# A change to a kernel

A Trainium2 kernel in raw Bass. Each change is traced through the code before it is run; then its result is given, and at the end why.

## The inputs

From the reference program:

~~~python
D_MODEL = 1024
BATCH = 1
SEQ = 256
DEPTH = 2
N_MIXERS = 4
GRID_W = 64
CONV_K = 5
NORM_EPS = 1e-6
GDN_HEADS = 8
GDN_DK = 128
GDN_DV = 128
GDN_CHUNK = 64
GDN_QK = GDN_HEADS * GDN_DK
GDN_V = GDN_HEADS * GDN_DV
GDN_CONV_CH = 2 * GDN_QK + GDN_V
GDN_IN = GDN_CONV_CH + GDN_V + 4 * GDN_HEADS
SSD_INNER = 2 * D_MODEL
SSD_HEADDIM = 64
SSD_HEADS = SSD_INNER // SSD_HEADDIM
SSD_GROUPS = 4
SSD_STATE = 128
SSD_CHUNK = 64
SSD_BC = SSD_GROUPS * SSD_STATE
SSD_CONV_CH = SSD_INNER + 2 * SSD_BC
SSD_IN = SSD_INNER + SSD_CONV_CH + 2 * SSD_HEADS
SWA_HEADS = 16
SWA_KV_HEADS = 4
SWA_HEADDIM = 64
SWA_WINDOW = 128
SWA_IN = (SWA_HEADS + 2 * SWA_KV_HEADS) * SWA_HEADDIM
SWA_OUT = SWA_HEADS * SWA_HEADDIM
ROPE_THETA = 10000.0
NA_HEADS = 16
NA_HEADDIM = 64
NA_ROWS = 8
NA_COLS = 16
NA_WIDTH = NA_HEADS * NA_HEADDIM
NA_IN = 3 * NA_WIDTH
PEER_HEADS = 8
PEER_NKEYS = 128
PEER_EXPERTS = PEER_NKEYS * PEER_NKEYS
PEER_QDIM = 256
PEER_HALF = PEER_QDIM // 2
PEER_TOPK = 16
~~~

The reference program's inputs, by name, type and shape:

~~~text
x: float32 [1, 256, 1024]
norm_mix: float32 [2, 1024]
norm_ffn: float32 [2, 1024]
norm_final: float32 [1024]
gdn_w_in: float32 [1, 1024, 4128]
gdn_conv: float32 [1, 5, 3072]
gdn_a_log: float32 [1, 2, 8]
gdn_dt_bias: float32 [1, 2, 8]
gdn_norm: float32 [1, 128]
gdn_w_out: float32 [1, 1024, 1024]
ssd_w_in: float32 [1, 1024, 5184]
ssd_conv: float32 [1, 5, 3072]
ssd_conv_b: float32 [1, 3072]
ssd_a_log: float32 [1, 2, 32]
ssd_dt_bias: float32 [1, 2, 32]
ssd_d: float32 [1, 32]
ssd_norm: float32 [1, 2048]
ssd_w_out: float32 [1, 2048, 1024]
swa_w_in: float32 [0, 1024, 1536]
swa_sink: float32 [0, 16]
swa_w_out: float32 [0, 1024, 1024]
na_w_in: float32 [0, 1024, 3072]
na_rpb: float32 [0, 16, 15, 31]
na_w_out: float32 [0, 1024, 1024]
peer_w_q: float32 [2, 1024, 2048]
peer_keys: float32 [2, 8, 2, 128, 128]
peer_u: float32 [2, 16384, 1024]
peer_v: float32 [2, 16384, 1024]
~~~

## The kernel

This version passes the check below. Parts that the changes do not touch are left out, as marked.

~~~python
from contextlib import ExitStack
import numpy as np
import concourse.bass as bass
from concourse import mybir
F32 = mybir.dt.float32
F32R = mybir.dt.float32r
U32 = mybir.dt.uint32
ALU = mybir.AluOpType
ACT = mybir.ActivationFunctionType
AX = mybir.AxisListType
P = 128
D = 1024
KD = D // P
T = 256
NT = T // P
EPS = 1e-6
TAPS = 5
GH = 8
GC = 3 * GH
GSYS = 2 * GH * NT
GPAIR = GH * NT
GB = GPAIR // 4
LEVELS = 7
SH = 32
SP_ = 64
SG = 4
SR = SH // SG
SI = SH * SP_
# ... lines 29 to 36 left out
EARLY = 56
EXP_AT, TURN_AT = 36, 48
CONV_BANKS = 3
# ... lines 40 to 46 stand in the diff
    order = []
    order += [(("gq", m), a["gdn_qkv"][m]) for m in range(GC)]
    for hf in range(2):
# ... lines 50 to 63 left out
def hybrid_encoder(nc, a, out):
    order, at, tables = weight_stream(a)
    ctx = ExitStack()
    with ctx:
# ... lines 68 to 71 left out
        PS = [ctx.enter_context(nc.psum_tensor(f"bank{i}", [P, 512], F32)) for i in range(8)]
        def cutter(tensor, size):
            at_column = [0]
            def take(*shape, dt=None):
                n = int(np.prod(shape))
                v = tensor[:, at_column[0]:at_column[0] + n]
                at_column[0] += n
                assert at_column[0] <= size, at_column
                if dt is not None:
                    v = v.bitcast(dt)
                if len(shape) > 1:
                    names = "abcd"[:len(shape)]
                    v = v.rearrange(f"p ({' '.join(names)}) -> p {' '.join(names)}", **dict(zip(names, shape)))
                return v
# ... lines 86 to 89 left out
        def flat(v, names):
            return v.rearrange(f"p {names} -> p ({names})")
# ... lines 92 to 97 left out
        p_ag = [sb("p_ag_" + s, [P, 2, T], F32R) for s in ("hi", "lo")]
        const = sb("const", [P, C_ALL, P])
# ... lines 100 to 105 left out
        ident = const[:, C_EYE, :]
        upper = const[:, C_UPI, :]
        lower = const[:, C_LOI, :]
        ones = const[:, C_ONE, :]
        iota = const[:, C_IOTA, :]
# ... lines 111 to 115 left out
        g_tiny = cutter(g_scratch, 512)
        g_ss, g_ms, g_root, g_inv, g_new, g_rstd = (g_tiny(NT, 2 * GH) for _ in range(6))
        g_conv = tiny(GC, TAPS)
# ... lines 119 to 125 stand in the diff
        g_lg = take(T)
        take = cutter(arena, P * T)
        g_feat = take(GC, T)
        g_tok = take(NT, GC, P)
        g_siluz = take(NT, D)
        g_AT = take(GSYS, P)
        g_T = take(GSYS, P)
        g_TT = take(GSYS, P)
        g_Y = take(GSYS, P)
# ... lines 135 to 141 stand in the diff
        g_Af = g_AT[:, GPAIR:2 * GPAIR, :]
        g_X = g_T[:, 0:GPAIR, :]
        g_XT = g_T[:, GPAIR:2 * GPAIR, :]
        g_YM = g_Y[:, 0:GPAIR, :]
        def solved(d, h, c):
            return g_TT[:, 2 * (h * NT + c) + 1 - d, :]
        def newest(level, first, count=1):
            b = 1 << level
            v = g_TT[:, 2 * first:2 * (first + count), :]
# ... lines 151 to 153 left out
        def by_block(v, level):
            return v.rearrange("p s (q e c) -> p s q e c", e=2, c=1 << level)
        g_vn = g_T
        g_kS = g_Y[:, 0:16, :]
        g_S = g_Y[:, 16:32, :]
# ... lines 159 to 164 left out
        take = cutter(work, 2304)
# ... lines 166 to 172 left out
        s_ss, s_ms, s_root, s_inv, s_new, s_rstd = (tiny(NT, SG) for _ in range(6))
        take = cutter(arena, P * T)
# ... lines 175 to 177 left out
        s_y = take(NT, SI)
# ... lines 179 to 185 left out
        take = cutter(arena, P * T)
# ... lines 187 to 205 left out
        take = cutter(work, 2304)
        p_T = take(3, T)
        p_A = take(8, P)
        p_B = [flat(v[:, :, :], "s t").rearrange("p (s d) -> p s d", s=4) for v in p_ag]
# ... lines 210 to 219 stand in the diff
        landed = [sem(f"unit_landed{i}") for i in range(RING)]
        hi_ready, lo_ready = sem("hi_ready"), sem("lo_ready")
# ... lines 222 to 225 left out
        row_hi, row_lo, picks, n_hTlo, oT_lo, keys_loaded, s_wg_loaded = sem("row_hi"), sem("row_lo"), sem("picks"), sem("n_hT_lo"), sem("oT_lo"), sem("keys_loaded"), sem("s_wg_loaded")
        x_added = sem("x_added")
# ... lines 228 to 237 stand in the diff
        block = ctx.enter_context(nc.Block())
        @block.sync
# ... lines 240 to 270 left out
        def _(pe):
            def mm(o, w, r, first=True, last=True):
                return pe.matmul(o, w, r, start=first, stop=last)
# ... lines 274 to 315 left out
                                       lambda p: w_part[p][:, s, :], first, last_one)
                    last.then_inc(half_used, 1)
            def by_channel(name, bank, fresh=None):
                columns(PS[bank][:, 0:T], at[name], fresh=fresh)
# ... lines 320 to 328 stand in the diff
                return last
            def turn_logits(lg, n):
                for t in range(NT):
                    last = pe.transpose(PS[3][:, T + t * n:T + (t + 1) * n], lg[0:n, t * P:(t + 1) * P], ident[0:n, 0:n])
                return last
            def gdn():
                def turn_tok(gi):
                    pe.wait_ge(SEM["g_silued"], 2 * gi + 2)
                    if gi >= 3:
                        pe.wait_ge(SEM["g_toksb"], gi - 2)
                    for t in range(NT):
                        for e in range(2):
                            last = pe.transpose(PS[4 + gi % 3][:, (2 * t + e) * P:(2 * t + e + 1) * P],
                                                g_feat[:, 2 * gi + e, t * P:(t + 1) * P], ident)
                    last.then_inc(SEM["g_tokps"], 1)
# ... lines 344 to 370 left out
                for gi in range(GH):
                    pe.wait_ge(SEM["g_qk"], gi // 2 + 1)
                    if gi == 3:
                        pe.wait_ge(row_lo, 1)
                    if gi >= 4:
                        pe.wait_ge(SEM["g_backsb"], gi - 3)
                    for e in range(2):
                        for t in range(NT):
                            last = pe.transpose(PS[4 + gi % 4][:, (2 * e + t) * P:(2 * e + t + 1) * P],
                                                g_tok[:, t, 2 * gi + e, :], ident)
                    last.then_inc(SEM["g_backps"], 1)
                pe.wait_ge(picks, 2)
                pe.wait_ge(row_lo, 1)
                pe.wait_ge(SEM["g_conved"], GC)
# ... lines 385 to 397 stand in the diff
                        last = mm(PS[2 + h % 2][:, T + c * P:T + (c + 1) * P], kT, g_feat[:, h, c * P:(c + 1) * P])
                    last.then_inc(SEM["g_kq"], 1)
                    if h < KD // 2:
                        by_token(("gz", 1), 6, h, h + 1)
                def x_step(n):
# ... lines 403 to 406 left out
                    for e in range(4):
                        last = pe.transpose(PS[4 + n % 2][:, e * P:(e + 1) * P], g_XT[:, 4 * b + e, :], ident)
                    last.then_inc(SEM["g_Xps"], 1)
                def y_step(n):
# ... lines 411 to 417 stand in the diff
                        last = mm(PS[n % 2][:, e * P:(e + 1) * P], g_AP[:, 4 * b + e, :], g_X[:, 4 * b + e, :])
                    last.then_inc(SEM["g_Yps"], 1)
                def z_step(n):
                    level, b = divmod(n, GB)
                    pe.wait_ge(SEM["g_Y"], n - GB + 1)
                    if n - 2 >= GB:
                        pe.wait_ge(SEM["g_TT"], n - 2 + 1)
                    for e in range(4):
                        last = mm(PS[6 + n % 2][:, e * P:(e + 1) * P], g_YM[:, 4 * b + e, :], newest(level, 4 * b + e))
                    last.then_inc(SEM["g_Zps"], 1)
                pe.wait_ge(SEM["g_zraw"], 2 * NT)
                for n in range(GB, LEVELS * GB + 2):
                    if n < LEVELS * GB:
                        x_step(n)
                    if GB <= n - 1 < LEVELS * GB:
# ... lines 433 to 435 left out
                pe.wait_ge(SEM["g_TT"], LEVELS * GB)
# ... lines 437 to 459 left out
                for q4 in range(4):
# ... lines 461 to 463 left out
                        last = mm(PS[q4][:, e * P:(e + 1) * P], solved(d, h0 + e, 1 - d),
                                  g_vp[:, d * GH + h0 + e, :])
# ... lines 466 to 472 stand in the diff
                            o = PS[4 + 2 * c + hg][:, e * P:(e + 1) * P]
                            f, r = system(0, 4 * hg + e, c), system(1, 4 * hg + e, c)
                            mm(o, g_tok[:, c, 4 * hg + e, :], g_vn[:, f, :], True, False)
                            last = mm(o, g_PTb[:, 4 * hg + e, c, :], g_vn[:, r, :], False, True)
                        last.then_inc(SEM["g_Ops"], 1)
                for t in range(NT):
                    pe.wait_ge(o_ready, t + 1)
                    for b in range(4):
                        for kk in range(2):
                            last = pe.transpose(PS[b][:, (2 * kk + t) * P:(2 * kk + t + 1) * P],
                                                g_o[:, t * GH + 2 * b + kk, :], ident)
# ... lines 484 to 488 left out
            def ssd():
# ... lines 490 to 498 left out
                def decay_sums():
# ... lines 500 to 512 left out
                    mm(PS[7][0:SH, 3 * P:4 * P], s_da[:, 1, r], lower).then_inc(SEM["s_cum"], 1)
                for m in range(SC):
# ... lines 515 to 517 left out
                    if m == 1:
                        pe.wait_ge(SEM["s_wg_lo"], 1)
                        gate_logits(s_wgs, 2 * SH).then_inc(SEM["s_lg_ps"], 1)
                    if m == 2:
                        pe.wait_ge(SEM["s_lg_sb"], 1)
                        turn_logits(s_lg, 2 * SH).then_inc(SEM["s_gate_ps"], 1)
# ... lines 524 to 529 left out
                for g in range(SG):
                    if g == 1:
                        pe.wait_ge(row_lo, 2)
                    if g >= 2:
                        pe.wait_ge(SEM["s_cb"], g - 1)
                    for st in range(NT):
                        last = mm(PS[6 + g % 2][:, st * T:(st + 1) * T], s_feat[:, SX + g, st * P:(st + 1) * P],
                                  s_feat[:, SX + SG + g, :])
                    last.then_inc(SEM["s_cbps"], 1)
# ... lines 539 to 545 stand in the diff
                        pe.wait_ge(SEM["s_e"], h - 1)
# ... lines 547 to 553 stand in the diff
                    if h % 4 == 0 and q >= 2:
                        pe.wait_ge(SEM["s_y"], q - 1)
                    pe.wait_ge(SEM["s_m"], h + 1)
# ... lines 557 to 561 left out
                    last.then_inc(SEM["s_yps"], 1)
                def gate_half(h):
                    nb, q, kk = h // SR, h // 2 % (KD // 2), h % 2
                    k = 2 * q + kk
                    if k == 0:
                        pe.wait_ge(SEM["s_zraw" if nb else "s_cb"], 2 * nb if nb else SG)
# ... lines 568 to 621 left out
            def values(lyr, i, n, it=0, tiles=0, first=False, last_one=False):
                pe.wait_ge(SEM["p_ag"], it * tiles + (P * lyr + i + 1))
# ... lines 624 to 683 left out
        def _(dve):
# ... lines 685 to 691 left out
            def rows(v, n):
                return v.rearrange("p (o c) -> p o c", o=1).to_broadcast([v.shape[0], n, v.shape[1]])
# ... lines 694 to 699 left out
            def norm_stats(i):
                dve.wait_ge(n_sq, 2 * NT * (i + 1))
                dve.scalar_tensor_tensor(n_ms, n_ss[:, 0], EPS, n_ss[:, 1], ALU.add, ALU.add).then_inc(n_mean, 1)
# ... lines 703 to 708 left out
            def norm(i):
# ... lines 710 to 714 left out
                for k in range(KD):
                    if k % 2 == 0:
                        dve.wait_ge(n_hT, KD * i + k + 2)
                    dve.scalar_tensor_tensor(hT[1][:, k, :], PS[turned(i) + k // 2][:, (k % 2) * T:(k % 2 + 1) * T], norm_w[:, i, k:k + 1],
                                             hT[0][:, k, :].bitcast(F32), ALU.mult, ALU.subtract).then_inc(n_hTlo, 1)
            def rest_of_rows(i, heads, o):
                dve.wait_ge(row_hi, i + 1)
                dve.tensor_tensor(o, PS[7][0:heads, :], row[0][0:heads, :].bitcast(F32), ALU.subtract).then_inc(row_lo, 1)
            def rest_of_oT(base, gi):
                dve.wait_ge(oT_ready, base + gi + 1)
                b = gi % 4
                dve.tensor_tensor(hT[1][:, 2 * b:2 * b + 2, :], PS[b][:, :].rearrange("p (e t) -> p e t", e=2),
                                  hT[0][:, 2 * b:2 * b + 2, :].bitcast(F32), ALU.subtract).then_inc(oT_lo, 1)
# ... lines 728 to 730 left out
            def rest_of_half(n, hf, it=0, step=0):
                dve.wait_ge(hi_ready, it * step + (2 * n + hf + 1))
                s = (2 * n + hf) % SPLIT
                dve.tensor_tensor(w_part[1][:, s, :], ring[:, n % RING, hf * 512:(hf + 1) * 512],
                                  w_part[0][:, s, :].bitcast(F32), ALU.subtract).then_inc(lo_ready, 1)
            def residual(last_unit):
                for hf in range(2):
                    dve.wait_ge(half_used, 2 * last_unit + hf + 1)
# ... lines 739 to 744 stand in the diff
                for j in (0, 1, 3, 4):
                    s = j - TAPS // 2
                    lo, hi = max(0, -s), T - max(0, s)
                    o = acc[:, m % 4, lo:hi]
                    ins = dve.scalar_tensor_tensor(o, bank[:, lo + s:hi + s], taps[:, m, j:j + 1], o, ALU.mult, ALU.add)
# ... lines 750 to 753 left out
            def gdn():
                def gate_input():
                    dve.wait_ge(SEM["g_gate_ps"], 1)
                    logits = PS[3][:, T:T + 64].rearrange("p (t c) -> p t c", t=NT)
                    link(dve.tensor_tensor(g_z, logits[:, :, 0:16], rows(g_bias, NT), ALU.add))
                    link(dve.tensor_scalar(g_mx, g_z, 0.0, None, ALU.max))
                    dve.scalar_tensor_tensor(g_ab, g_mx, -2.0, g_z, ALU.mult, ALU.add).then_inc(SEM["g_gateb"], 1)
                def gate_output():
                    dve.wait_ge(SEM["g_gact"], 1)
                    link(dve.tensor_tensor(g_z, g_mx, g_ab, ALU.add))
                    dve.scalar_tensor_tensor(g_g, g_z, -1.0, rows(g_nega, NT), ALU.mult, ALU.mult).then_inc(SEM["g_gg"], 1)
                    dve.wait_ge(SEM["g_betas"], 1)
                    dve.tensor_scalar(g_beta, g_beta, 1.0, None, ALU.add).then_inc(SEM["g_beta_sum"], 1)
# ... lines 767 to 769 left out
                def tok_copy(gi):
                    dve.wait_ge(SEM["g_tokps"], gi + 1)
                    dve.tensor_copy(g_tok[:, :, 2 * gi:2 * gi + 2, :],
                                    PS[4 + gi % 3][:, :].rearrange("p (t e d) -> p t e d", t=NT, e=2)
                                    ).then_inc(SEM["g_toksb"], 1)
                for m in range(GC):
# ... lines 776 to 784 left out
                        gate_output()
                    if m == 10:
# ... lines 787 to 792 stand in the diff
                dve.wait_ge(SEM["g_sqsum"], GH)
                dve.tensor_scalar(g_ms, g_ss, 1.0, EPS, ALU.mult, ALU.add).then_inc(SEM["g_mean"], 1)
                dve.wait_ge(SEM["g_root"], 1)
                polish(g_ms, g_root, g_inv, g_new, g_rstd)
                tok_copy(11)
                dve.wait_ge(SEM["g_toksb"], 12)
                for j in range(4):
# ... lines 800 to 838 stand in the diff
                    level, b = divmod(n, GB)
                    dve.wait_ge(SEM["g_Yps"], n - GB + 1)
                    dve.tensor_tensor(g_YM[:, 4 * b:4 * b + 4, :], PS[n % 2][:, :].rearrange("p (s d) -> p s d", s=4),
                                      rows(levels[:, level, :], 4), ALU.mult).then_inc(SEM["g_Y"], 1)
                def extend(n):
                    level, b = divmod(n, GB)
                    v = newest(level, 4 * b, 4)
                    if level:
                        dve.wait_ge(SEM["g_Zps"], n - GB + 1)
                        change = PS[6 + n % 2][:, :].rearrange("p (s d) -> p s d", s=4)
                    else:
                        dve.wait_ge(SEM["g_mask"], n + 1)
                        change = g_mask[:, 4 * (n % 2):4 * (n % 2) + 4, :]
                    change = by_block(change, level)
                    if level in (0, LEVELS - 1):
                        last = dve.tensor_tensor(v, v, change, ALU.subtract)
                    else:
                        for e in range(2):
                            last = dve.tensor_tensor(v[:, :, :, e, :], v[:, :, :, e, :], change[:, :, :, e, :], ALU.subtract)
                    last.then_inc(SEM["g_TT"], 1)
# ... lines 859 to 861 left out
                for n in range(GB, LEVELS * GB + 1):
                    if n < LEVELS * GB:
# ... lines 864 to 869 left out
                def bank(i):
# ... lines 871 to 874 left out
                for q4 in range(4):
                    dve.wait_ge(SEM["g_U0"], q4 + 1)
                    dve.tensor_tensor(vn(q4, q4 // 2), bank(q4), quad(g_beta, q4, q4 // 2), ALU.mult).then_inc(SEM["g_vn0"], 1)
                for q4 in range(4):
# ... lines 879 to 883 left out
                    dve.tensor_tensor(vp, g_tok[:, c, 2 * GH + h0:2 * GH + h0 + 4, :], vp, ALU.subtract).then_inc(SEM["g_v1"], 1)
# ... lines 885 to 887 left out
                for q4 in range(4):
                    dve.wait_ge(SEM["g_U1"], q4 + 1)
                    dve.tensor_tensor(vn(q4, 1 - q4 // 2), bank(q4), quad(g_beta, q4, 1 - q4 // 2), ALU.mult).then_inc(SEM["g_vn1"], 1)
                dve.wait_ge(SEM["g_int"], 4)
                ss, ms, root, inv, new, rstd = (v[:, 0, :] for v in (g_ss, g_ms, g_root, g_inv, g_new, g_rstd))
                for t in range(NT):
                    for b in (2 * t, 2 * t + 1):
                        dve.wait_ge(SEM["g_Ops"], b + 1)
                        q = (1 - t) * GH + 4 * (b % 2)
                        dve.tensor_tensor(g_o[:, 4 * b:4 * b + 4, :], bank(4 + b), g_inter[:, q:q + 4, :], ALU.add).then_inc(SEM["g_O"], 1)
                    s = slice(t * GH, (t + 1) * GH)
                    dve.wait_ge(SEM["g_osum"], t + 1)
                    dve.tensor_scalar(ms[:, s], ss[:, s], 1.0 / P, EPS, ALU.mult, ALU.add).then_inc(SEM["g_omean"], 1)
# ... lines 901 to 905 left out
                    v = flat(g_o[:, s, :], "s d")
# ... lines 907 to 910 left out
            def ssd():
                def gate_input():
                    dve.wait_ge(SEM["s_gate_ps"], 1)
                    logits = PS[3][:, T:T + 128].rearrange("p (t c) -> p t c", t=NT)
                    link(dve.tensor_tensor(s_z, logits, rows(s_bias, NT), ALU.add))
                    link(dve.tensor_scalar(s_mx, s_z, 0.0, None, ALU.max))
                    dve.scalar_tensor_tensor(s_ab, s_mx, -2.0, s_z, ALU.mult, ALU.add).then_inc(SEM["s_gateb"], 1)
                def gate_output():
                    dve.wait_ge(SEM["s_gact"], 1)
# ... lines 920 to 930 stand in the diff
                                    PS[4 + gi % 3][:, :].rearrange("p (t w) -> p t w", t=NT)).then_inc(SEM["s_toksb"], 1)
                for m in range(SC):
# ... lines 933 to 935 left out
                    if m == 1:
                        dve.wait_ge(SEM["s_lg_ps"], 1)
                        dve.tensor_copy(s_lg[0:2 * SH, :], PS[3][0:2 * SH, 0:T]).then_inc(SEM["s_lg_sb"], 1)
# ... lines 939 to 942 left out
                    if m == 10:
                        dve.wait_ge(SEM["s_cum"], 1)
                        dve.tensor_copy(flat(s_ac, "t c"), PS[3][:, 0:128]).then_inc(SEM["s_cumsb"], 1)
# ... lines 946 to 949 left out
                dve.wait_ge(SEM["s_logdt"], 1)
                dve.wait_ge(SEM["s_cumsb"], 1)
                dve.tensor_tensor(s_nac, s_nac, s_ac, ALU.subtract).then_inc(SEM["s_nac"], 1)
                for g in range(SG):
                    dve.wait_ge(SEM["s_cbps"], g + 1)
                    v = PS[6 + g % 2][:, :].rearrange("p (q i) -> p q i", i=P)
                    dve.tensor_copy(s_CB[:, g, :, 0, :], v[:, 0:4:3, :])
                    dve.tensor_copy(s_CB[:, g, :, 1, :], v[:, 1:3, :]).then_inc(SEM["s_cb"], 1)
                dve.wait_ge(SEM["s_cb"], SG)
                def weigh(h):
                    dve.wait_ge(SEM["s_sum"], h + 1)
                    if h >= 2:
                        dve.wait_ge(SEM["s_yps"], h - 1)
                    dve.tensor_tensor(s_M[:, h % 2], s_CB[:, h // SR], s_E[:, h % 2, :, 0:2, :], ALU.mult).then_inc(SEM["s_m"], 1)
                def four_out(q):
                    dve.wait_ge(SEM["s_yps"], 4 * (q + 1))
                    dve.wait_ge(SEM["s_skip"], NT * (q // 2 + 1))
                    v = slice(q * T, (q + 1) * T)
                    dve.tensor_tensor(s_y[:, :, v], PS[4 + q % 2][:, :].rearrange("p (t w) -> p t w", t=NT), s_skip[:, :, v],
                                      ALU.add).then_inc(SEM["s_y"], 1)
                def gate_out(g):
                    dve.wait_ge(half_used, 2 * (at[("sz", g, 3)] + 1))
                    for t in range(NT):
                        dve.tensor_copy(s_siluz[:, t, g * 512:(g + 1) * 512], PS[6 + t][:, :]).then_inc(SEM["s_zraw"], 1)
# ... lines 974 to 984 left out
                for t in range(NT):
                    v = s_y[:, t, (SG - 1) * 512:]
                    dve.wait_ge(SEM["s_y"], 2 * SG)
                    dve.wait_ge(SEM["s_zs"], NT * (SG - 1) + t + 1)
                    dve.tensor_tensor(v, v, s_siluz[:, t, (SG - 1) * 512:], ALU.mult).then_inc(SEM["s_yg"], 1)
                dve.wait_ge(SEM["s_ss"], NT * SG)
                dve.tensor_scalar(s_ms, s_ss, 1.0 / 512, EPS, ALU.mult, ALU.add).then_inc(SEM["s_mean"], 1)
                dve.wait_ge(SEM["s_root"], 1)
# ... lines 993 to 1012 left out
            def route(lyr):
# ... lines 1014 to 1031 left out
                dve.tensor_tensor(p_gate, p_best, p_best[:, :, 0:1].to_broadcast([P, NT * PH, TOPK]),
                                  ALU.subtract).then_inc(SEM["p_ex"], 1)
# ... lines 1034 to 1080 left out
                def weigh_hidden(i, it=0):
                    dve.wait_ge(SEM["p_gelu"], it * 4 + (P * lyr + i + 1))
                    row = p_map[:, i, :] if isinstance(it, int) else flat(p_map[:, bass.ds(it * 4 + i, 1), :], "i t")
# ... lines 1084 to 1101 left out
            def experts(lyr):
# ... lines 1103 to 1107 left out
                def parts(i, it=0, tiles=0):
# ... lines 1109 to 1112 left out
                    dve.tensor_tensor(p_ag[1][:, i % 2, :], v, p_ag[0][:, i % 2, :].bitcast(F32),
                                      ALU.subtract).then_inc(SEM["p_ag"], 1)
# ... lines 1115 to 1148 left out
        def _(act):
# ... lines 1150 to 1189 left out
            def rows_out(heads):
                copy(row[0][0:heads, :], PS[7][0:heads, :]).then_inc(row_hi, 1)
                copy(pick[0:SH, :], const[0:SH, C_EYE, 0:SH]).then_inc(picks, 1)
                copy(pick[SH:2 * SH, :], const[SH:2 * SH, C_EYE, SH:2 * SH]).then_inc(picks, 1)
# ... lines 1194 to 1196 left out
            def gdn():
                def gate_exps():
                    act.wait_ge(SEM["g_gateb"], 1)
                    logits = PS[3][:, T:T + 64].rearrange("p (t c) -> p t c", t=NT)
                    act.activation(g_beta, logits[:, :, 16:32], ACT.Exp, scale=-1.0).then_inc(SEM["g_betas"], 1)
                    act.activation(g_nega, g_alog, ACT.Exp)
                    act.activation(g_ab, g_ab, ACT.Exp).then_inc(SEM["g_gexp"], 1)
                def z_out(hf, bank):
                    act.wait_ge(half_used, 2 * (at[("gz", hf, 3)] + 1))
                    for t in range(NT):
                        copy(g_siluz[:, t, hf * 512:(hf + 1) * 512], PS[bank + t][:, :]).then_inc(SEM["g_zraw"], 1)
# ... lines 1208 to 1211 left out
                for m in range(GC):
# ... lines 1213 to 1218 left out
                    if m in (1, 2, 4, 6):
                        s = slice((m - 1 if m < 3 else m // 2) * 8, (m if m < 3 else m // 2 + 1) * 8)
                        copy(g_TT[:, s, :], const[:, C_EYE:C_EYE + 1, :].to_broadcast([P, 8, P])).then_inc(SEM["g_eye"], 1)
# ... lines 1222 to 1227 left out
                    if m >= 7 and m % 2 and (m - 7) // 2 < GH:
                        gi = (m - 7) // 2
                        act.wait_ge(SEM["g_toksb"], gi + 1)
                        if gi:
                            act.wait_ge(SEM["g_sqsum"], gi)
# ... lines 1233 to 1236 left out
                        last.then_inc(SEM["g_sqsum"], 1)
# ... lines 1238 to 1240 left out
                act.wait_ge(SEM["g_mean"], 1)
                act.activation(g_root, g_ms, ACT.Sqrt).then_inc(SEM["g_root"], 1)
# ... lines 1243 to 1246 left out
                act.wait_ge(SEM["g_cumsb"], 1)
                act.activation(g_eg, g_gc, ACT.Exp).then_inc(SEM["g_exps"], 1)
                act.activation(g_wx, g_gt, ACT.Exp).then_inc(SEM["g_exps"], 1)
                for gi in range(GH):
# ... lines 1251 to 1258 stand in the diff
                        z_out(1, 6)
                def pick_xt(n):
                    level, b = divmod(n, GB)
                    w = 1 << level
                    act.wait_ge(SEM["g_TT"], n - GB + 1)
                    src = g_TT[:, 8 * b:8 * b + 8, :].rearrange("p (s f) (q e c) -> p s f q e c", f=2, e=2, c=w)
                    dst = by_block(g_XT[:, 4 * b:4 * b + 4, :], level)
# ... lines 1266 to 1283 left out
                for t in range(NT):
# ... lines 1285 to 1291 left out
                    act.activation(g_root[:, 0, s], g_ms[:, 0, s], ACT.Sqrt).then_inc(SEM["g_oroot"], 1)
# ... lines 1293 to 1297 left out
            def ssd():
                def silu(m):
                    act.wait_ge(SEM["s_conved"], m + 1)
                    act.activation(s_feat[:, m, :], s_acc[:, m % 4, :], ACT.Silu, bias=s_cbias[:, m:m + 1]).then_inc(SEM["s_silued"], 1)
                for m in range(SC):
# ... lines 1303 to 1308 left out
                    if m == 3:
                        act.wait_ge(SEM["s_gateb"], 1)
                        act.activation(s_nega, s_alog, ACT.Exp)
                        act.activation(s_ab, s_ab, ACT.Exp).then_inc(SEM["s_gexp"], 1)
# ... lines 1313 to 1318 left out
                act.wait_ge(SEM["s_floor"], 1)
                act.activation(s_nac, s_z, ACT.Ln).then_inc(SEM["s_logdt"], 1)
                act.wait_ge(SEM["s_nac"], 1)
                act.wait_ge(SEM["s_toksb"], SX // 2)
                def group_gate(g):
                    for t in range(NT):
                        v = s_siluz[:, t, g * 512:(g + 1) * 512]
                        if g < SG - 1:
                            act.wait_ge(SEM["s_zraw"], NT * g + t + 1)
# ... lines 1328 to 1331 left out
                def group_squares(g):
                    for t in range(NT):
                        act.wait_ge(SEM["s_yg"], 2 * g + t + 1)
                        act.activation(s_junk, s_y[:, t, g * 512:(g + 1) * 512], ACT.Square,
                                       accum_out=s_ss[:, t, g:g + 1]).then_inc(SEM["s_ss"], 1)
                        act.wait_ge(SEM["s_ss"], 2 * g + t + 1)
                for h in range(SH):
                    act.wait_ge(SEM["s_bc"], h + 1)
                    if h >= 2:
                        act.wait_ge(SEM["s_m"], h - 1)
# ... lines 1342 to 1345 left out
                    act.activation(flat(e[:, 1, 1:3, :], "s i"), b1[:, P:3 * P], ACT.Exp, bias=s_nac[:, 1, SH + h:SH + h + 1]
                                   ).then_inc(SEM["s_e"], 1)
# ... lines 1348 to 1355 left out
                act.wait_ge(SEM["s_mean"], 1)
                act.activation(s_root, s_ms, ACT.Sqrt).then_inc(SEM["s_root"], 1)
# ... lines 1358 to 1378 left out
            def experts(lyr):
# ... lines 1380 to 1400 left out
                act.activation(p_gate, p_gate, ACT.Exp).then_inc(SEM["p_exd"], 1)
# ... lines 1402 to 1404 left out
                def weighed_rows(it, q, first=False):
# ... lines 1406 to 1412 left out
                    for e in range(2):
                        tok = bass.ds(it * 16 + (4 * q + 2 + e), 1)
                        row = p_A[:, 4 * (q % 2) + 2 + e, :]
                        act.activation(row, row, ACT.Relu, bias=p_T[:, 2, tok], scale=p_minus[:, tok]).then_inc(SEM["p_hotS"], 1)
# ... lines 1417 to 1437 left out
            act.dma_start(const[:, :, :], a["const"]).then_inc(const_loaded, 16)
# ... lines 1439 to 1451 left out
        def _(pool):
            def rows(v, n):
                return v.rearrange("p (o c) -> p o c", o=1).to_broadcast([v.shape[0], n, v.shape[1]])
# ... lines 1455 to 1465 left out
            def rest_of_unit(n, it=0, step=0):
                for hf in range(2):
                    pool.wait_ge(hi_ready, it * step + (2 * n + hf + 1))
                    s = (2 * n + hf) % SPLIT
                    pool.tensor_tensor(w_part[1][:, s, :], ring[:, n % RING, hf * 512:(hf + 1) * 512],
                                       w_part[0][:, s, :].bitcast(F32), ALU.subtract).then_inc(lo_ready, 1)
# ... lines 1472 to 1482 left out
            def split_gates(wg, parts, hi, lo):
                pool.tensor_copy(parts[0], wg).then_inc(hi, 1)
                pool.wait_ge(hi, 1)
                pool.tensor_tensor(parts[1], wg, parts[0].bitcast(F32), ALU.subtract).then_inc(lo, 1)
            pool.wait_ge(small_loaded, 16 * N_SMALL)
# ... lines 1488 to 1504 stand in the diff
                pool.tensor_tensor(g_kS[:, 4 * q4:4 * q4 + 4, :], g_tok[:, d, GH + h0:GH + h0 + 4, :],
                                   wide(g_wx[:, d, d * GH + h0:d * GH + h0 + 4], P), ALU.mult).then_inc(SEM["g_kS"], 1)
            for t in range(NT):
                pool.wait_ge(SEM["g_zs"], t + 1)
                v = g_siluz[:, t, :].rearrange("p (h d) -> p h d", h=GH)
                pool.tensor_tensor(v, v, rows(g_gain[:, 0, :], GH), ALU.mult).then_inc(SEM["g_gz"], 1)
# ... lines 1511 to 1531 left out
            for h in range(SH):
                pool.wait_ge(SEM["s_e"], h + 1)
                e = s_E[:, h % 2]
                pool.tensor_tensor(e[:, :, 0, :], e[:, :, 0, :], e[:, :, 2, :], ALU.add).then_inc(SEM["s_sum"], 1)
                if h % SR == 1:
                    skip(h // SR)
                if h > SR and h % SR == 4:
                    g = h // SR - 1
                    pool.wait_ge(SEM["s_y"], 2 * (g + 1))
# ... lines 1541 to 1548 left out
def layout(i):
# ... lines 1550 to 1560 left out
    masks, levels = host_constants()
# ... lines 1562 to 1594 left out
~~~

## The check

Each version is built for the chip and then run in the instruction-level simulator with its race detector on. The run must end, and the outputs must be finite and agree with the reference within bounds. A version can fail by a data race, a semaphore race, a deadlock, NaN or inf, wrong values, a read of memory that it has not written, or a refusal by the build. The simulator fills memory that was never written with NaN and refuses most reads of bytes that still belong to an earlier tile.

## Change 1, to the kernel above

~~~diff
--- before.py
+++ after.py
@@ -40,7 +40,7 @@
 def host_constants():
     j, i = np.arange(P)[:, None], np.arange(P)[None, :]
     rows = [j == i, j <= i, j >= i, np.ones((P, P)), np.broadcast_to(i, (P, P))]
-    levels = [(i // (1 << level)) ^ 1 == j // (1 << level) for level in range(LEVELS)] + [j < i]
+    levels = [(i // (1 << level)) ^ 1 == j // (1 << level) for level in range(LEVELS)]
     return [np.stack([np.asarray(r, np.float32) for r in m], axis=1) for m in (rows, levels)]
 C_EYE, C_UPI, C_LOI, C_ONE, C_IOTA, C_ALL = range(6)
 def weight_stream(a):
@@ -119,7 +119,7 @@
         g_bias, g_alog, g_nega = (tiny(2 * GH) for _ in range(3))
         g_z, g_mx, g_ab, g_g, g_beta, g_gc, g_gt, g_wx, g_eg, g_egq = (g_tiny(NT, 2 * GH) for _ in range(10))
         take = cutter(work, 2304)
-        levels = take((LEVELS + 1) * P // 2).bitcast(mybir.dt.float16).rearrange("p (l d) -> p l d", d=P)
+        levels = take(LEVELS * P // 2).bitcast(mybir.dt.float16).rearrange("p (l d) -> p l d", d=P)
         g_wg = take(KD, 4 * GH)
         g_gain = take(1, P)
         g_wgs = [p[:, 0, :].rearrange("p (k c) -> p k c", k=KD) for p in p_ag]
@@ -135,7 +135,7 @@
         spare = take(2048)
         g_acc = flat(g_Y, "s d")[:, 0:4 * T].rearrange("p (s w) -> p s w", s=4)
         g_E = g_feat[:, 2 * GH:3 * GH, :]
-        g_tmp = g_Y[:, 0:16, :]
+        g_Er = flat(g_Y[:, 0:2 * GH, :], "s d").rearrange("p (h t) -> p h t", h=GH)
         g_PTb = spare.rearrange("p (h c d) -> p h c d", h=GH, c=NT)
         g_mask = g_tok[:, 0, 0:GH, :]
         g_AP = g_AT[:, 0:GPAIR, :]
@@ -210,10 +210,10 @@
         p_minus = g_scratch[:, 0:T]
         p_minus_key = g_scratch[:, T:2 * T]
         p_act = take(2, T)
-        row = [flat(p[0:SH, :, :], "s t") for p in p_ag]
+        row = [flat(p_ag[0][i * SH:(i + 1) * SH, :, :], "s t") for i in range(2)]
         pick = sb("pick", [2 * SH, SH], F32R)[:, :]
         s_row = flat(p_ag[0][0:2 * SH, :, :], "s t")
-        s_mask = flat(p_ag[1][:, :, :], "s t")
+        mask = flat(p_ag[1][:, :, :], "s t")
         x_loaded, small_loaded, gain_loaded = sem("x_loaded"), sem("small_loaded"), sem("gain_loaded")
         const_loaded = sem("const_loaded")
         last_gain_loaded = sem("last_gain_loaded")
@@ -228,10 +228,10 @@
         oT_psum, oT_ready, o_ready = sem("oT_psum"), sem("oT_ready"), sem("o_ready")
         SEM = {s: sem(s) for s in (
             "g_wg_hi g_wg_lo g_lg_ps g_lg_sb s_wg_hi s_wg_lo s_lg_ps s_lg_sb g_zraw g_beta_sum g_gate_ps g_zs g_centred g_conved g_silued g_gateb g_gact g_gexp g_gg g_betas g_cum g_cumsb g_exps "
-            "g_tokps g_toksb g_sqsum g_mean g_root g_qk g_backps g_backsb g_bc g_dexp g_logE g_E g_kq g_QE g_Ah g_A g_P g_mask g_Yps g_Y "
+            "g_tokps g_toksb g_sqsum g_mean g_root g_qk g_backps g_backsb g_bc g_minus g_E g_kq g_Ah g_A g_P g_mask g_Yps g_Y "
             "g_Zps g_TT g_eye g_XT g_Xps g_X g_kS g_U0 g_vn0 g_S1ps g_S1 g_RQ g_v1 g_int g_U1 g_vn1 g_Ops g_O g_osum g_omean g_oroot g_gz "
             "s_gate_ps s_gateb s_gexp s_yg s_zs s_centred s_conved s_silued s_gact s_da s_cum s_cumsb s_nac s_tokps s_toksb s_skip "
-            "s_cbps s_cb s_bc s_floor s_logdt s_masked s_zraw s_e s_sum s_m s_yps s_y s_ss s_mean s_root "
+            "s_cbps s_cb s_bc s_floor s_logdt masked s_zraw s_e s_sum s_m s_yps s_y s_ss s_mean s_root "
             "p_q p_sps p_s p_ex p_exd p_key p_Tps p_Tsb p_hot p_hotS p_hotB p_dist p_mapps p_mul p_gelu p_gated p_ag_hi p_ag "
             "finished stored").split()}
         N_SMALL = 11
@@ -320,9 +320,11 @@
             def out_row(name, k, tiles):
                 rows_of(at[(name, k)], lambda p, t: hT[p][:, k % KD, t * P:(t + 1) * P], k == 0, k == tiles - 1)
             def spread_row(bank, h, heads):
-                w = pick[0:heads, h:h + 1].to_broadcast([heads, P])
-                mm(bank[:, :], w, row[0][0:heads, :], True, False)
-                return mm(bank[:, :], w, row[1][0:heads, :], False, True)
+                for i in range(2):
+                    w = pick[i * SH:i * SH + heads, h:h + 1].to_broadcast([heads, P])
+                    mm(bank[:, :], w, row[i][0:heads, :], i == 0, False)
+                both = mask[:, 0:4 * P].rearrange("p (d o i) -> p d o i", d=2, o=2)[:, :, 0:1, :].to_broadcast([P, 2, NT, P])
+                return mm(bank[:, :].rearrange("p (d c i) -> p d c i", d=2, c=NT), mask[:, 3 * P:4 * P], both, False, True)
             def gate_logits(wg, n):
                 for k in range(KD):
                     last = part_mm(PS[3][0:n, 0:T], lambda p: wg[p][:, k, :], lambda p: hT[p][:, k, :], k == 0, k == KD - 1)
@@ -385,13 +387,15 @@
                 pe.wait_ge(SEM["g_zraw"], NT)
                 for h in range(GH):
                     if h >= 2:
-                        pe.wait_ge(SEM["g_dexp"], h - 1)
+                        pe.wait_ge(SEM["g_E"], h - 1)
+                    if h == 0:
+                        pe.wait_ge(SEM["masked"], 4)
                     spread_row(PS[h % 2], h, GH).then_inc(SEM["g_bc"], 1)
                     if h == 0:
-                        pe.wait_ge(SEM["g_cumsb"], 1)
+                        pe.wait_ge(SEM["g_minus"], 1)
                         pe.wait_ge(SEM["g_backsb"], GH)
                     if h >= 2:
-                        pe.wait_ge(SEM["g_QE"], h - 1)
+                        pe.wait_ge(SEM["g_P"], h - 1)
                     for c in range(NT):
                         kT = g_feat[:, GH + h, c * P:(c + 1) * P]
                         mm(PS[2 + h % 2][:, c * P:(c + 1) * P], kT, kT)
@@ -411,7 +415,7 @@
                     b = n % GB
                     pe.wait_ge(SEM["g_X"], n - GB + 1)
                     if n == GB:
-                        pe.wait_ge(SEM["g_dexp"], GH)
+                        pe.wait_ge(SEM["g_E"], GH)
                     if n - 2 >= GB:
                         pe.wait_ge(SEM["g_Y"], n - 2 - GB + 1)
                     for e in range(4):
@@ -466,7 +470,7 @@
                     last.then_inc(SEM["g_U1"], 1)
                 pe.wait_ge(SEM["g_int"], 4)
                 pe.wait_ge(SEM["g_vn1"], 4)
-                pe.wait_ge(SEM["g_P"], 2 * NT)
+                pe.wait_ge(SEM["g_P"], GH)
                 for c in range(NT):
                     for hg in range(2):
                         for e in range(4):
@@ -539,7 +543,7 @@
                 pe.wait_ge(picks, 4)
                 pe.wait_ge(row_lo, 2)
                 pe.wait_ge(SEM["s_cumsb"], 1)
-                pe.wait_ge(SEM["s_masked"], 4)
+                pe.wait_ge(SEM["masked"], 8)
                 pe.wait_ge(SEM["s_conved"], SC)
                 def spread(h):
                     if h >= 2:
@@ -547,7 +551,7 @@
                     for st in range(NT):
                         o = PS[2 * (h % 2) + st][:, 0:3 * P]
                         mm(o, pick[:, h:h + 1].to_broadcast([2 * SH, P]), s_row[:, st * P:(st + 3) * P], True, False)
-                        last = mm(o, s_mask[:, 3 * P:4 * P], s_mask[:, 0:3 * P], False, True)
+                        last = mm(o, mask[:, 3 * P:4 * P], mask[:, 0:3 * P], False, True)
                     last.then_inc(SEM["s_bc"], 1)
                 def y_head(h):
                     q = h // 4
@@ -739,6 +743,11 @@
                     for t in range(NT):
                         v = x_sb[:, t, hf * 512:(hf + 1) * 512]
                         dve.tensor_tensor(v, PS[4 + 2 * t + hf][:, :], v, ALU.add).then_inc(x_added, 1)
+            def make_mask():
+                dve.tensor_scalar(mask[:, 0:P], upper, 1.0, 1.0e30, ALU.subtract, ALU.mult).then_inc(SEM["masked"], 1)
+                dve.tensor_scalar(mask[:, P:2 * P], upper, 0.0, None, ALU.mult).then_inc(SEM["masked"], 1)
+                dve.tensor_scalar(mask[:, 2 * P:3 * P], lower, 1.0, 1.0e30, ALU.subtract, ALU.mult).then_inc(SEM["masked"], 1)
+                dve.tensor_copy(mask[:, 3 * P:4 * P], ident).then_inc(SEM["masked"], 1)
             def conv(m, acc, taps, centred, conved):
                 dve.wait_ge(centred, m + 1)
                 bank = PS[m % CONV_BANKS]
@@ -787,6 +796,9 @@
                         dve.wait_ge(SEM["g_cum"], 1)
                         link(dve.tensor_copy(flat(g_gc, "t c"), PS[3][:, 0:32]))
                         dve.tensor_tensor(flat(g_gt, "t c"), PS[3][:, 32:64], flat(g_gc, "t c"), ALU.subtract).then_inc(SEM["g_cumsb"], 1)
+                        dve.tensor_scalar(g_z, g_gc, -1.0, None, ALU.mult).then_inc(SEM["g_minus"], 1)
+                    if m == 12:
+                        make_mask()
                     if m == 14:
                         rest_of_rows(0, GH, row[1][0:GH, :])
                 tok_copy(10)
@@ -800,39 +812,22 @@
                     v = g_tok[:, :, 4 * j:4 * j + 4, :]
                     r = g_rstd[:, :, 4 * j:4 * j + 4].rearrange("p t (c o) -> p t c o", o=1).to_broadcast([P, NT, 4, P])
                     dve.tensor_tensor(v, v, r, ALU.mult).then_inc(SEM["g_qk"], 1)
-                def decay(h):
-                    dve.wait_ge(SEM["g_bc"], h + 1)
-                    tmp = g_tmp[:, 2 * (h % 2):2 * (h % 2) + 2, :]
-                    for c in range(NT):
-                        lo = slice(c * P, (c + 1) * P)
-                        dve.tensor_scalar(g_E[:, h, lo], PS[h % 2][:, lo], g_gc[:, c, h:h + 1], 0.0, ALU.subtract, ALU.min)
-                        last = dve.tensor_scalar(tmp[:, c, :], PS[h % 2][:, T + c * P:T + (c + 1) * P],
-                                                 g_gc[:, c, GH + h:GH + h + 1], 0.0, ALU.subtract, ALU.min)
-                    last.then_inc(SEM["g_dexp"], 1)
-                    dve.wait_ge(SEM["g_dexp"], h + 1)
-                    dve.tensor_tensor(g_E[:, h, :], g_E[:, h, :], flat(tmp, "c d"), ALU.add).then_inc(SEM["g_logE"], 1)
                 def system_rows(h):
                     dve.wait_ge(SEM["g_kq"], h + 1)
                     dve.wait_ge(SEM["g_E"], h + 1)
                     bank = PS[2 + h % 2]
-                    for d, o in enumerate((g_Af, g_AP)):
+                    for d, (o, E) in enumerate(((g_Af, g_E), (g_AP, g_Er))):
                         for c in range(NT):
                             last = dve.scalar_tensor_tensor(
                                 o[:, h * NT + c, :], bank[:, c * P:(c + 1) * P],
-                                g_beta[:, c, d * GH + h:d * GH + h + 1], g_E[:, h, c * P:(c + 1) * P], ALU.mult, ALU.mult)
+                                g_beta[:, c, d * GH + h:d * GH + h + 1], E[:, h, c * P:(c + 1) * P], ALU.mult, ALU.mult)
                     last.then_inc(SEM["g_Ah"], 1)
-                    dve.wait_ge(SEM["g_Ah"], h + 1)
-                    dve.scalar_tensor_tensor(g_E[:, h, :], bank[:, T:2 * T], P ** -0.5, g_E[:, h, :], ALU.mult,
-                                             ALU.mult).then_inc(SEM["g_QE"], 1)
-                    if h % 2:
-                        s = slice(4 * (h // 2), 4 * (h // 2) + 4)
-                        dve.copy_predicated(g_AP[:, s, :], rows(levels[:, LEVELS, :].bitcast(mybir.dt.uint16), 4),
-                                            g_Af[:, s, :]).then_inc(SEM["g_A"], 1)
+                    kq = bank[:, T:2 * T].rearrange("p (c i) -> p c i", c=NT)
+                    Ef, Er = (E[:, h, :].rearrange("p (c i) -> p c i", c=NT) for E in (g_E, g_Er))
+                    dve.scalar_tensor_tensor(g_tok[:, :, h, :], kq, P ** -0.5, Ef, ALU.mult, ALU.mult)
+                    dve.scalar_tensor_tensor(g_PTb[:, h, :, :], kq, P ** -0.5, Er, ALU.mult, ALU.mult).then_inc(SEM["g_P"], 1)
                 for h in range(GH):
-                    decay(h)
-                    if h:
-                        system_rows(h - 1)
-                system_rows(GH - 1)
+                    system_rows(h)
                 dve.wait_ge(SEM["g_exps"], 2)
                 link(dve.tensor_scalar(g_egq, g_eg, P ** -0.5, None, ALU.mult))
                 def mask_y(n):
@@ -920,11 +915,6 @@
                     link(dve.tensor_tensor(s_dt, s_mx, s_ab, ALU.add))
                     dve.scalar_tensor_tensor(s_da, s_dt, -1.0, rows(s_nega, NT), ALU.mult, ALU.mult).then_inc(SEM["s_da"], 1)
                     dve.tensor_scalar(s_z, s_dt, 1.0e-37, None, ALU.max).then_inc(SEM["s_floor"], 1)
-                def make_mask():
-                    dve.tensor_scalar(s_mask[:, 0:P], upper, 1.0, 1.0e30, ALU.subtract, ALU.mult).then_inc(SEM["s_masked"], 1)
-                    dve.tensor_scalar(s_mask[:, P:2 * P], upper, 0.0, None, ALU.mult).then_inc(SEM["s_masked"], 1)
-                    dve.tensor_scalar(s_mask[:, 2 * P:3 * P], lower, 1.0, 1.0e30, ALU.subtract, ALU.mult).then_inc(SEM["s_masked"], 1)
-                    dve.tensor_copy(s_mask[:, 3 * P:4 * P], ident).then_inc(SEM["s_masked"], 1)
                 def tok_copy(gi):
                     dve.wait_ge(SEM["s_tokps"], gi + 1)
                     dve.tensor_copy(s_tok[:, :, gi * T:(gi + 1) * T],
@@ -1251,8 +1241,12 @@
                     act.wait_ge(SEM["g_backps"], gi + 1)
                     copy(g_feat[:, 2 * gi:2 * gi + 2, :], PS[4 + gi % 4][:, :].rearrange("p (e t) -> p e t", e=2)).then_inc(SEM["g_backsb"], 1)
                 for h in range(GH):
-                    act.wait_ge(SEM["g_logE"], h + 1)
-                    act.activation(g_E[:, h, :], g_E[:, h, :], ACT.Exp).then_inc(SEM["g_E"], 1)
+                    act.wait_ge(SEM["g_bc"], h + 1)
+                    for d, E in enumerate((g_E, g_Er)):
+                        for c in range(NT):
+                            last = act.activation(E[:, h, c * P:(c + 1) * P], PS[h % 2][:, (2 * d + c) * P:(2 * d + c + 1) * P],
+                                                  ACT.Exp, bias=g_z[:, c, d * GH + h:d * GH + h + 1])
+                    last.then_inc(SEM["g_E"], 1)
                     if h < 4:
                         split(z + 6 + h)
                     if h == 5:
@@ -1488,17 +1482,15 @@
             split_gates(g_wg, g_wgs, SEM["g_wg_hi"], SEM["g_wg_lo"])
             rest_of_units(0, at[("go", 2)])
             for b in range(GB):
+                pool.wait_ge(SEM["g_Ah"], 2 * (b + 1))
+                s = slice(4 * b, 4 * b + 4)
+                pool.tensor_tensor(g_AP[:, s, :], g_AP[:, s, :], g_Af[:, s, :], ALU.add).then_inc(SEM["g_A"], 1)
                 pool.wait_ge(SEM["g_A"], b + 1)
                 if b >= 2:
                     pool.wait_ge(SEM["g_TT"], b - 1)
                 pool.tensor_tensor(g_mask[:, 4 * (b % 2):4 * (b % 2) + 4, :], g_AP[:, 4 * b:4 * b + 4, :],
                                    rows(levels[:, 0, :], 4), ALU.mult).then_inc(SEM["g_mask"], 1)
             pool.wait_ge(SEM["g_TT"], GB)
-            pool.wait_ge(SEM["g_QE"], GH)
-            QE = g_E.rearrange("p h (c i) -> p h c i", c=NT)
-            for c in range(NT):
-                pool.tensor_tensor(g_tok[:, c, 0:GH, :], QE[:, :, c, :], rows(upper, GH), ALU.mult).then_inc(SEM["g_P"], 1)
-                pool.tensor_tensor(g_PTb[:, :, c, :], QE[:, :, c, :], rows(lower, GH), ALU.mult).then_inc(SEM["g_P"], 1)
             pool.wait_ge(SEM["g_U0"], 1)
             for q4 in range(4):
                 d, h0 = q4 // 2, 4 * (q4 % 2)
~~~

### Trace

**Step 1. Inventory, in diff order.**
- `host_constants`: the `j < i` level goes. `levels` shrinks to LEVELS planes.
- `g_tmp` becomes `g_Er`, a view of `g_Y` slots 0..15 as [8 heads, 256].
- `row[i]` becomes partitions 32i..32i+31 of `p_ag[0]`. `s_mask` is renamed `mask` (`p_ag[1]`).
- Semaphores: `g_dexp`, `g_logE`, `g_QE` go, `g_minus` comes, `s_masked` becomes `masked`.
- `spread_row`: two row matmuls plus one mask matmul into a bank.
- PE head loop: waits on `g_E`, `masked`, `g_minus`, `g_P`. `y_step` waits `g_E`; the output stage waits `g_P` at GH.
- SSD: waits `masked` at 8 and reads `mask`.
- DVE: shared `make_mask`, called at m == 12; `g_z` becomes minus `g_gc`.
- DVE: `decay` is removed. `system_rows` writes `g_tok[:, :, h, :]` and `g_PTb`.
- ACT: Exp straight from PSUM into `g_E` and `g_Er`.
- Pool: `g_AP += g_Af`, then the level-0 mask product; the old triangle products go.

**Step 2. Levels and the sum replacing `copy_predicated`.** Is any reader of plane LEVELS left? The only printed one was the removed `copy_predicated`; `mask_y` uses `level` up to 6. Adding `g_Af` (zero for j > i) to `g_AP` (zero for j < i) gives each triangle its old value and changes only the diagonal. The level masks `(i // (1 << level)) ^ 1 == j // (1 << level)` keep only sibling blocks, and at level 0 they drop the diagonal. At higher levels X is meant to be block diagonal, so a diagonal element of A reaches only the block that the mask discards. The changed diagonal does no harm.

**Step 3. Mask and decay values.** `both` takes columns 0:128 (upper minus one, times 1e30) for d = 0 and 256:384 (lower) for d = 1, repeated for c. The output is the same [P, 2, 2, P] shape, 512 fp32, one bank. ACT then reads column block `2*d + c` with bias `g_z[:, c, d*GH+h]` = minus `g_gc`. The former code subtracted the same columns at `lo` and at `T + c*P`. Masked entries are about -1e30, whose Exp is 0; unmasked ones are at most about 0. Values are finite and agree with the old product of clipped exponentials on each triangle.

**Step 4. Who writes the new operands first?** `mask` reuses the bytes of `g_wgs[1]`. DVE waits `g_cum` at m == 10, downstream of the gate logits, before `make_mask` at m == 12. PE waits `masked` at 4 before the first spread. `row[1]` at partition 32 is written by `rest_of_rows`, and `row_lo` is waited on. `pick` rows 32..39 are covered by `picks` at 2. For `g_z`, PE raises `g_bc` for h = 0 before it waits `g_minus`, so ACT has no direct wait on it. However, the `masked` increments come from later instructions in DVE's strict FIFO queue. That path is indirect and is left as a lesser doubt.

**Step 5. Banks in the head loop.** Bank h%2 is written by PE for h = 0, 1 freely and for h = 2 after `g_E` reaches 1, when ACT has read head 0. At h = 7 the wait is 6, so head 5 has been read. Bank 2 + h%2 for h = 2 waits `g_P` at 1, incremented by the last DVE reader of that bank. ACT and DVE are covered by these two waits.

One concern remains inside `spread_row`: the i = 0 matmul reads partitions 0..7 and the i = 1 matmul partitions 32..39, both into the same bank. The Trainium skill's PSUM page says two TensorE writes from different row tiles into one bank and quadrant can collide and that software must keep them apart. No wait stands between the two. Whether the simulator models this cannot be settled from the code.

**Step 6. The new destination `g_tok[:, :, h, :]`.** What else occupies it? An unchanged line says `g_mask = g_tok[:, 0, 0:GH, :]`, so `g_mask` slot s is exactly `g_tok[:, 0, s, :]`. In the old version Pool wrote P there only after `pool.wait_ge(SEM["g_TT"], GB)`, when every level-0 mask block had been consumed. That wait survives, but the P writes are now in DVE's `system_rows`, ahead of it.

**Step 7. First trips by hand.**
- DVE, h = 0: writes A, `g_Ah` = 1, then writes `g_tok[:, 0, 0, :]` among others, `g_P` = 1.
- DVE, h = 1: writes A, `g_Ah` = 2. The P write into `g_tok[:, 0, 1, :]` comes after that increment.
- Pool, b = 0: `g_Ah` at 2 passes. It adds, waits `g_A` at 1, then writes `g_mask` slots 0..3, that is `g_tok[:, 0, 0..3, :]`.
- DVE, h = 2 and 3: write `g_tok[:, 0, 2, :]` and `g_tok[:, 0, 3, :]`.

Is DVE at h = 2 ordered with Pool's b = 0 write? `system_rows` waits only on `g_kq` and `g_E`. Those trace back to PE (`g_P`, `g_E`, `g_minus`, `g_backsb`, among others) and to ACT (`g_bc`). None depends on `g_A` or `g_mask`. In the other direction Pool waits `g_Ah` at 2, which precedes the P writes of heads 1, 2 and 3. Two engines write the same SBUF bytes with no order between them.

**Step 8. Middle and last trips.** For b = 1 Pool needs `g_Ah` at 4 and writes slots 4..7, while DVE writes heads 4..7 there with no wait. For b = 2 and 3 `g_TT` at 1 and 2 orders Pool after `extend(0)` and `extend(1)`, which follow the whole `system_rows` loop in DVE program order, so Pool then overwrites forward P of chunk 0 for all eight heads. Even a lucky schedule feeds mask products to the output matmul `mm(o, g_tok[:, c, 4 * hg + e, :], ...)` for c = 0. Before that, `extend(0)` can subtract P instead of the masked system in slots 2 and 3.

**Step 9. Remaining places.** `g_Er` over `g_Y` is last read by DVE in `system_rows`, and `g_YM` is written later by DVE in `mask_y`, behind the wait in the `link` that writes `g_egq`, so it closes. `g_PTb` in `spare` meets no other printed writer. The `masked` count of 8 in SSD fits two `make_mask` calls, the second in left-out lines.

**Step 10. Forecast.** The surest fault is the overlap of `g_mask` with the relocated P writes: DVE and Pool write `g_tok[:, 0, 2, :]` with nothing ordering them, which the race detector should report. Wrong values would follow on any schedule, but later. The row-tile concern of step 5 falls in the same class and is less certain. The version is expected to fail by a data race.

Verdict before the run: it fails with a data race (chance of passing: 3 in 100).

### Result

The version failed with a data race.

~~~text
PsumBankConflict: PSUM bank conflict (core 0): PE WRITE(bank0) and the earlier PE WRITE(bank0) both use PSUM bank 0, partitions 0-31, and nothing orders them: the earlier instruction is PE instruction #757 and engine PE is only synchronized with PE instructions through #740. PSUM collision: two Tensor Engine matmuls from different row tiles (stationary operands at SBUF partitions 0 and 32, tiling mode 32x128) write the same PSUM bank quadrant (partitions 0-127 and 0-127) without ordering. The PE array runs different row tiles of one tiling mode concurrently; on trn2 this is NRT error 1004 (PSUM_COLLISION) at 4 or more fp32 columns per matmul and silently wrong sums at 1-2 columns.
Prior Instruction I-1413 :  PE Matmult wait:S[masked]>=4 out=[dt.float32@bank0_set:[[512, 128], [1, 512]]] in=[dt.float32r@p_ag_hi_set:[[512, 8], [1, 512]], dt.float32r@pick_set:[[32, 8], [0, 128]]] start_tensor_calc=True stop_tensor_calc=False tile_size=(32, 128) tile_position=(0, 0) 
Current Instruction I-1414 :  PE Matmult out=[dt.float32@bank0_set:[[512, 128], [1, 512]]] in=[dt.float32r@p_ag_hi_set+16384:[[512, 8], [1, 512]], dt.float32r@pick_set+1024:[[32, 8], [0, 128]]] start_tensor_calc=False stop_tensor_calc=False tile_size=(32, 128) tile_position=(32, 0) 
~~~

## Trying a fix

Step 5 named this pair as its lesser doubt: `spread_row`'s `i == 0` matmul (I-1413, partition 0) and `i == 1` matmul (I-1414, partition 32) both write bank0 unordered. The new `row` split made them different row tiles; a completion wait can separate them. Step 6's `g_mask` overlap needs mending too, with bytes already dead.

~~~diff
--- before.py
+++ after.py
@@ -138,5 +138,5 @@
         g_Er = flat(g_Y[:, 0:2 * GH, :], "s d").rearrange("p (h t) -> p h t", h=GH)
         g_PTb = spare.rearrange("p (h c d) -> p h c d", h=GH, c=NT)
-        g_mask = g_tok[:, 0, 0:GH, :]
+        g_mask = flat(g_E[:, 0:4, :], "h t").rearrange("p (s d) -> p s d", d=P)
         g_AP = g_AT[:, 0:GPAIR, :]
         g_Af = g_AT[:, GPAIR:2 * GPAIR, :]
@@ -229,5 +229,5 @@
         SEM = {s: sem(s) for s in (
             "g_wg_hi g_wg_lo g_lg_ps g_lg_sb s_wg_hi s_wg_lo s_lg_ps s_lg_sb g_zraw g_beta_sum g_gate_ps g_zs g_centred g_conved g_silued g_gateb g_gact g_gexp g_gg g_betas g_cum g_cumsb g_exps "
-            "g_tokps g_toksb g_sqsum g_mean g_root g_qk g_backps g_backsb g_bc g_minus g_E g_kq g_Ah g_A g_P g_mask g_Yps g_Y "
+            "g_tokps g_toksb g_sqsum g_mean g_root g_qk g_backps g_backsb g_row g_bc g_minus g_E g_kq g_Ah g_A g_P g_mask g_Yps g_Y "
             "g_Zps g_TT g_eye g_XT g_Xps g_X g_kS g_U0 g_vn0 g_S1ps g_S1 g_RQ g_v1 g_int g_U1 g_vn1 g_Ops g_O g_osum g_omean g_oroot g_gz "
             "s_gate_ps s_gateb s_gexp s_yg s_zs s_centred s_conved s_silued s_gact s_da s_cum s_cumsb s_nac s_tokps s_toksb s_skip "
@@ -323,5 +323,6 @@
                 for i in range(2):
                     w = pick[i * SH:i * SH + heads, h:h + 1].to_broadcast([heads, P])
-                    mm(bank[:, :], w, row[i][0:heads, :], i == 0, False)
+                    mm(bank[:, :], w, row[i][0:heads, :], i == 0, False).then_inc(SEM["g_row"], 1)
+                    pe.wait_ge(SEM["g_row"], 2 * h + i + 1)
                 both = mask[:, 0:4 * P].rearrange("p (d o i) -> p d o i", d=2, o=2)[:, :, 0:1, :].to_broadcast([P, 2, NT, P])
                 return mm(bank[:, :].rearrange("p (d c i) -> p d c i", d=2, c=NT), mask[:, 3 * P:4 * P], both, False, True)
@@ -1484,4 +1485,5 @@
             for b in range(GB):
                 pool.wait_ge(SEM["g_Ah"], 2 * (b + 1))
+                pool.wait_ge(SEM["g_P"], 2 * (b + 1))
                 s = slice(4 * b, 4 * b + 4)
                 pool.tensor_tensor(g_AP[:, s, :], g_AP[:, s, :], g_Af[:, s, :], ALU.add).then_inc(SEM["g_A"], 1)
~~~

Each row matmul now completes before the next write to its bank, the mask matmul included; `g_row` reaches 16 over eight heads. `g_mask` takes `g_E` heads 0 to 3: `g_P` at 2 and 4 shows that DVE has read them, and `g_TT` guards reuse. DVE never waits for Pool in the head loop, so no cycle forms. The earlier `g_PTb` writes into `spare`, which left-out lines may use, remain the main risk. A pass is likelier than not. Chance of passing: 77 in 100.

The patched version passed the check.

The run confirms that the completion wait after the `i == 0` matmul removes the collision; the patched version was not run on a chip. The wait after `i == 1` was not shown to be needed, and the `g_mask` move was not tested alone. The patch cures the fault and gives up the overlap of the row matmuls and some of Pool's with DVE: its wait on `g_P` makes the one on `g_Ah` redundant. The `spare` risk was a guess at left-out lines. Step 5 raised the row-tile pair as a concern; it was step 10 that ranked it below the overlap.

## Why change 1 failed

The rule, from the message and the PSUM page alike: different row tiles of one tiling mode run concurrently and may not write one bank and quadrant unordered; accumulation into one sum does not excuse it. Before the change `row[0]` and `row[1]` both began at partition 0, in separate tensors, so they shared a row tile and queue order was enough.

The fault is one of the chip too: the message and the PSUM page give error 1004 at 4 or more fp32 columns per matmul. Not run there.

The trace in hindsight. The outcome was forecast from a different main cause: the finding was the `g_mask` overlap, while the message reports the row tiles that step 5 described correctly. Step 10's ranking did not hold: it calls the overlap "the surest fault" and the row-tile concern "less certain". The collision is met first, at h = 0, with no wait between the two matmuls on any schedule. Step 5's open question whether the simulator models it is settled: it does.

The second fault, in steps 6 to 8, stands against the printed code, though no message shown reports it. The patched version lacks it: `g_mask` now lies in heads 0 to 3 of `g_E`, which Pool writes after DVE's last read of them. Step 2's block-diagonal argument rests on left-out lines.

To carry over. When a change makes matmul operands start at different 32-partition offsets, for one accumulation or for several, check each matmul's row tile and whether two of them write one PSUM bank and quadrant with no wait between. Put a completion wait between them, give each row tile its own bank, or merge them into one contraction, the last only after every added row holds finite data.
